# A change to a kernel

A Trainium2 kernel in Tile. Each change is traced through the code before it is run; then its result is given, and at the end why.

## The inputs

From the reference program:

~~~python
D_MODEL = 1024
BATCH = 1
SEQ = 512
DEPTH = 1
MIX_WIDTH = 2 * D_MODEL
GROUP_WIDTH = MIX_WIDTH // 4
MEM_LEN = 256
EPS = 1e-6
MOBA_HEADS = 8
MOBA_HEAD_DIM = GROUP_WIDTH // MOBA_HEADS
MOBA_BLOCK = 256
MOBA_TOPK = 3
MOBA_Q_CHUNK = 16
NSA_HEADS = 8
NSA_KV_HEADS = 2
NSA_HEAD_DIM = GROUP_WIDTH // NSA_HEADS
NSA_KV_WIDTH = NSA_KV_HEADS * NSA_HEAD_DIM
NSA_CMP_LEN = 32
NSA_CMP_STRIDE = 16
NSA_CMP_HIDDEN = 128
NSA_SLC_BLOCK = 64
NSA_SLC_TOPK = 16
NSA_WINDOW = 512
NSA_Q_CHUNK = 64
RET_HEADS = 4
RET_KEY_DIM = 64
RET_VAL_DIM = GROUP_WIDTH // RET_HEADS
RET_QK_WIDTH = RET_HEADS * RET_KEY_DIM
RET_CHUNK = 128
MEM_HEADS = 4
MEM_HEAD_DIM = GROUP_WIDTH // MEM_HEADS
IN_SPLITS = (
    GROUP_WIDTH, GROUP_WIDTH, GROUP_WIDTH,
    GROUP_WIDTH,
    NSA_KV_WIDTH, NSA_KV_WIDTH,
    NSA_KV_WIDTH, NSA_KV_WIDTH,
    NSA_KV_WIDTH, NSA_KV_WIDTH,
    3 * NSA_HEADS,
    RET_QK_WIDTH, RET_QK_WIDTH, GROUP_WIDTH,
    GROUP_WIDTH,
    MIX_WIDTH,
)
def setup_inputs(seed: int = 0) -> dict:
    key = jax.random.key(seed)
    ks = jax.random.split(key, 16)
    f32 = jnp.float32
    def normal(k, shape, scale):
        return jax.random.normal(k, shape, f32) * scale
    L = DEPTH
    cmp_in = NSA_CMP_LEN * NSA_HEAD_DIM
    return {
        "x": normal(ks[0], (BATCH, SEQ, D_MODEL), 1.0),
        "mem": normal(ks[1], (BATCH, MEM_LEN, D_MODEL), 1.0),
        "pre_norm_g": 1.0 + normal(ks[2], (L, D_MODEL), 0.02),
        "post_norm_g": 1.0 + normal(ks[3], (L, D_MODEL), 0.02),
        "mem_norm_g": 1.0 + normal(ks[4], (L, D_MODEL), 0.02),
        "w_in": normal(ks[5], (L, D_MODEL, IN_COLS), D_MODEL ** -0.5),
        "w_mem_kv": normal(ks[6], (L, D_MODEL, 2 * GROUP_WIDTH), D_MODEL ** -0.5),
        "nsa_pe_k": normal(ks[7], (L, NSA_CMP_LEN, NSA_HEAD_DIM), 0.1),
        "nsa_w1_k": normal(ks[8], (L, cmp_in, NSA_CMP_HIDDEN), cmp_in ** -0.5),
        "nsa_w2_k": normal(ks[9], (L, NSA_CMP_HIDDEN, NSA_HEAD_DIM), NSA_CMP_HIDDEN ** -0.5),
        "nsa_pe_v": normal(ks[10], (L, NSA_CMP_LEN, NSA_HEAD_DIM), 0.1),
        "nsa_w1_v": normal(ks[11], (L, cmp_in, NSA_CMP_HIDDEN), cmp_in ** -0.5),
        "nsa_w2_v": normal(ks[12], (L, NSA_CMP_HIDDEN, NSA_HEAD_DIM), NSA_CMP_HIDDEN ** -0.5),
        "ret_gn_g": 1.0 + normal(ks[13], (L, GROUP_WIDTH), 0.02),
        "w_out": normal(ks[14], (L, MIX_WIDTH, D_MODEL), MIX_WIDTH ** -0.5),
    }
def setup_inputs(seed=0):
    import zlib
    import numpy as np
    out = dict(_drawn_inputs(seed))
    spreads = {}
    factors = {'post_norm_g': 13.1,
     'mem_norm_g': 8.0,
     'nsa_pe_k': 64.0,
     'nsa_pe_v': 17.305,
     'ret_gn_g': 22.099,
     'nsa_w1_k': 8.0,
     'nsa_w2_k': 8.0,
     'nsa_w1_v': 3.174}
    for name, (base, spread) in spreads.items():
        noise = np.random.default_rng([zlib.crc32(name.encode()), seed]).standard_normal(out[name].shape)
        drawn = base * np.exp(spread * noise) if base else spread * noise
        out[name] = __import__('jax').numpy.asarray(drawn.astype(out[name].dtype))
    for name, factor in factors.items():
        out[name] = (out[name] * factor).astype(out[name].dtype)
    return out
~~~

## The kernel

This version passes the check below. Parts that the changes do not touch are left out, as marked.

~~~python
import math
from contextlib import ExitStack
import numpy as np
import concourse.bass as bass
import concourse.tile as tile
from concourse import mybir
F32 = mybir.dt.float32
F32R = mybir.dt.float32r
AF = mybir.ActivationFunctionType
ALU = mybir.AluOpType
AX = mybir.AxisListType
PSUM = bass.MemoryType.PSUM
S = 512
D = 1024
NEG = -3.0e38
EPS = 1e-6
COLS = {}
_o = 0
for _n, _w in (("mq", 512), ("mk", 512), ("mv", 512), ("nq", 512), ("nkc", 128), ("nvc", 128), ("nks", 128),
               ("nvs", 128), ("nkw", 128), ("nvw", 128), ("gate", 24), ("rq", 256), ("rk", 256), ("rv", 512),
               ("cq", 512), ("z", 2048)):
    COLS[_n] = (_o, _w)
    _o += _w
def _win(name, a=0, b=None):
    o, w = COLS[name]
    return ("w_in", o + a, o + (w if b is None else b))
JOBS = [
    ("NV", [_win("nvs", 0, 64), _win("nvw", 0, 64), _win("nvs", 64, 128), _win("nvw", 64, 128), _win("gate")]),
# ... lines 29 to 37 stand in the diff
    ("BV0", [_win("mv", 0, 256)]),
    ("BQK0", [_win("mq", 0, 128), _win("mk", 0, 128)]),
    ("BQK1", [_win("mq", 128, 256), _win("mk", 128, 256)]),
    ("BV1", [_win("mv", 256, 512)]),
    ("BQK2", [_win("mq", 256, 384), _win("mk", 256, 384)]),
    ("BQK3", [_win("mq", 384, 512), _win("mk", 384, 512)]),
    ("ZR0", [_win("z", 1024, 1280)]), ("ZR1", [_win("z", 1280, 1536)]),
    ("MK0", [("w_mem", 0, 256)]), ("MK1", [("w_mem", 256, 512)]),
    ("MV0", [("w_mem", 512, 768)]), ("MV1", [("w_mem", 768, 1024)]),
    ("CQ0", [_win("cq", 0, 256)]), ("CQ1", [_win("cq", 256, 512)]),
    ("RQ", [_win("rq")]), ("RK", [_win("rk")]),
    ("RV0", [_win("rv", 0, 256)]), ("RV1", [_win("rv", 256, 512)]),
# ... lines 50 to 54 left out
def _pieces():
    table, off = {}, 0
    for name, spec in JOBS:
        if isinstance(spec, str):
# ... lines 59 to 67 left out
def pack_weights(w_in, w_mem, w1_k, w1_v, w_out):
    src = {"w_in": w_in.reshape(8, 128, -1), "w_mem": w_mem.reshape(8, 128, -1)}
# ... lines 70 to 85 left out
def shape_constants():
# ... lines 87 to 94 left out
    consts = np.concatenate([cmask, rmask, cmpm], axis=1).astype(np.float32)
# ... lines 96 to 100 left out
    for sign, f in ((1, 1.0), (-1, 0.125)):
        dec = (grow ** sign * f)[:, :, None]
        for fn in (np.cos, np.sin):
            t = (fn(ang)[:, None, :] * dec).reshape(4, 128, 4, 32).transpose(1, 0, 2, 3)
            tabs.append(t.reshape(128, 512))
    return ident, consts, np.concatenate(tabs, axis=1).astype(np.float32)
def small_params(pe_k, pe_v, w2_k, w2_v):
    pes = []
    for pe in (pe_k, pe_v):
        t = pe.reshape(16, 2, 64).transpose(2, 1, 0).reshape(64, 32)
        pes.append(np.concatenate([t, t], axis=0))
# ... lines 112 to 127 stand in the diff
    sb = ctx.enter_context(tc.tile_pool(name="sb", bufs=1))
    psum = ctx.enter_context(tc.tile_pool(name="ps", bufs=1, space=PSUM))
    def bank(tag):
        tag = BANKS[tag]
        return psum.tile([128, 512], F32, name="b" + tag, tag="b" + tag, bufs=PS_BUFS[tag])
    def t_(shape, dt, tag, bufs=1):
        return sb.tile(shape, dt, name=tag, tag=tag, bufs=bufs)
    def mm(out, a, b, first, last):
        PE.matmul(out, a, b, start=first, stop=last)
    def cost(n):
        return max(107, 0.4235 * n)
    free = list(range(SLOTS))
    def grab(n):
        while len(free) < n:
            yield ("wait", lambda: len(free) >= n)
        return [free.pop(0) for _ in range(n)]
    def slot(i, shape, dt):
        return sb.tile(shape, dt, name=f"R{i}", tag=f"R{i}", bufs=1)
    done = set()
    pending = []
    acc = {"g": 0.0, "a": 0.0, "r": 1.0, "G": 0.0, "hold": 0.0}
    def later(name):
        pending.append((acc["G"] + LATER, name))
    def need(*names):
# ... lines 152 to 162 stand in the diff
    cmask, rmask = consts[:, 0:128], consts[:, 128:256]
    cmpm = consts[:, 256:384].rearrange("p (i n) -> p i n", i=4)
    pe_cols = (small[:, 0:32], small[:, 32:64])
    w2raw = small[:, 64:256]
    DVE.memset(eps, EPS)
    plist, pindex = [], {}
    def plan(*names):
        for i in range(len(PIECES[names[0]])):
            for name in names:
                pindex[name, i] = len(plist)
                plist.append((name, i))
    raw, wt = {}, {}
    state = {"load": 0, "split": 0}
    def load_to(i):
        while state["load"] <= min(i, len(plist) - 1):
# ... lines 178 to 181 left out
            src = io["w"][off:off + 128 * n].rearrange("(p f) -> p f", p=128)
            for c in (slice(0, 560), slice(560, 1120)) if j == 0 else (slice(0, n),):
                nc.sync.dma_start(raw[j][:, c], src[:, c])
            state["load"] += 1
    def split_to(i):
        while state["split"] <= min(i, len(plist) - 1):
# ... lines 188 to 192 left out
            eng = DVE if (name in ("MK0", "MK1", "MV0", "MV1") and k == 1) else POOL
# ... lines 194 to 200 left out
                        {"P": POOL, "V": DVE}[he].tensor_copy(w[:, 0, c], raw[j][:, c])
                    {"P": POOL, "V": DVE}[le].tensor_tensor(w[:, 1, c], raw[j][:, c], w[:, 0, c].bitcast(F32),
                                                            op=ALU.subtract)
# ... lines 204 to 215 left out
    def split_rows(H, L, ps, scale=None):
# ... lines 217 to 225 left out
        ACT.activation(junk, xt, AF.Square, accum_out=st[:, 0:1])
        ACT.activation(st[:, 1:2], st[:, 0:1], AF.Sqrt, bias=eps, scale=1.0 / D)
        DVE.reciprocal(st[:, 0:1], st[:, 1:2])
    def x_columns(t, xt):
        for c in range(2):
# ... lines 231 to 234 left out
            src = pT.rearrange("p (k q) -> p k q", k=4)
# ... lines 236 to 250 left out
    def mem_scale(ids):
# ... lines 252 to 255 left out
        for t in range(2):
            DVE.tensor_scalar(mem_x[t], mem_x[t], mst[t][:, 0:1], None, op0=ALU.mult)
            yield 0
    def mem_columns():
        ids = yield from grab(4)
        mem_ids["x"] = ids
        for k2 in range(4):
            mt = slot(ids[k2], [128, 2, 2, 256], F32R)
            for k in range(2):
                kt = 2 * k2 + k
                pT = bank("T")
                for t in range(2):
                    PE.transpose(pT[:, 128 * t:128 * t + 128], mem_x[t][:, 128 * kt:128 * kt + 128], ident)
                H, L = mt[:, 0, k, :], mt[:, 1, k, :]
                memT.append((H, L))
                ACT.activation(H, pT[:, 0:256], AF.Copy, scale=mem_g[:, kt:kt + 1])
                DVE.scalar_tensor_tensor(L, pT[:, 0:256], mem_g[:, kt:kt + 1], H.bitcast(F32),
# ... lines 273 to 282 stand in the diff
    qtiles, ktiles, vtiles = {}, {}, {}
    def q_pair(keys, ps, scale, sid):
        t = slot(sid, [128, 2, 512], F32R)
        for a in range(2):
            r, o = slice(64 * a, 64 * a + 64), slice(64 - 64 * a, 128 - 64 * a)
            q = t[:, a, :]
            ACT.activation(q[r], ps[r], AF.Copy, scale=scale)
            DVE.scalar_tensor_tensor(q[o], ps[r], scale, q[r].bitcast(F32), op0=ALU.mult, op1=ALU.subtract)
            qtiles[keys[a]] = q
    def k_pair(keys, ps, sids):
        ks = [slot(i, [128, 2, 512], F32R) for i in sids]
        rows = [slice(0, 64), slice(64, 128)]
        for a in range(2):
            ACT.copy(ks[a][rows[a], 0, :], ps[rows[a]])
            DVE.tensor_tensor(ks[a][rows[a], 1, :], ps[rows[a]], ks[a][rows[a], 0, :].bitcast(F32), op=ALU.subtract)
        for a in range(2):
            DVE.tensor_copy(ks[a][rows[1 - a]], ks[a][rows[a]].bitcast(F32))
            ktiles[keys[a]] = ks[a]
    def h_cols(kt):
# ... lines 302 to 304 left out
    def dim_job(name, cols, N, evac):
        ps = [bank("G") for _ in range(2)]
        for pi in range(2):
            w = piece(name, pi)
            for m in range(2):
                for k in range(4):
                    kt = 4 * pi + k
                    H, L = cols(kt)
                    c = slice(256 * k + 128 * m, 256 * k + 128 * m + 128)
                    mm(ps[m][:, :N], w[:, 0, c], H, kt == 0, False)
                    mm(ps[m][:, :N], w[:, 0, c], L, False, False)
                    mm(ps[m][:, :N], w[:, 1, c], H, False, kt == 7)
                    yield 3 * cost(N)
                if pi == 1:
                    evac(m, ps[m])
                    yield 0
        later(name)
    def tok_tile(name, cols, t, n, evac, ahead=2, then=None):
        ps = bank("G")
        tk = slice(128 * t, 128 * t + 128)
        for pi in range(2):
            w = piece(name, pi, max(ahead - pi, 0))
            for k in range(4):
                kt = 4 * pi + k
                H, L = cols(kt)
# ... lines 330 to 342 left out
    def v_evac(sids):
        vs = [slot(i, [128, 2, 4, 128], F32R) for i in sids]
        def evac(t, ps):
            for a in range(2):
                src = ps[:, 128 * a:128 * a + 128].rearrange("p (h d) -> p h d", h=2)
                split_rows(vs[a][:, :, t, 0:64], vs[a][:, :, t, 64:128], src)
        return vs, evac
    def nv_evac(sids):
        vs, base = v_evac(sids)
        def evac(t, ps):
            base(t, ps)
            DVE.tensor_copy(gates[:, t, :], ps[:, 256:280])
            if t == 3:
                gt = gates.rearrange("p t c -> p (t c)")
                ACT.activation(gt, gt, AF.Exp, scale=-1.0)
                DVE.tensor_scalar(gt, gt, 2.0, 2.0, op0=ALU.mult, op1=ALU.add)
                DVE.reciprocal(gt, gt)
        return vs, evac
    mk, mv, cq = {}, {}, {}
    def mk_evac(h0, sid):
        tile_ = slot(sid, [128, 2, 2, 256], F32R)
        def evac(m, ps):
            mk[h0 + m] = tile_[:, m]
            split_rows(tile_[:, m, 0, :], tile_[:, m, 1, :], ps[:, 0:256])
        return evac
    def mv_evac(c0, tiles):
        def evac(t, ps):
            mv[t] = tiles[t]
            c = slice(c0, c0 + 256)
            split_rows(tiles[t][:, 0, c], tiles[t][:, 1, c], ps[:, 0:256])
        return evac
    def cq_evac(h0, sids):
        def evac(m, ps):
            q = slot(sids[m], [128, 2, 512], F32R)
            cq[h0 + m] = q
            split_rows(q[:, 0, :], q[:, 1, :], ps, 128.0 ** -0.5)
        return evac
    cmp_f, cmp_hid = {}, {}
    def nkvc_evac(sids):
        def evac(m, ps):
            f = slot(sids[m], [128, 16, 64], F32)
            f4 = f.rearrange("p k (g n) -> p k g n", g=2)
            DVE.memset(f4[:, :, :, 31:32], 0.0)
            tmp = t_([128, 512], F32, "P", PB)
            ACT.copy(tmp, ps)
            pv = tmp.rearrange("p (n c) -> p c n", c=16)
            pe = pe_cols[m].rearrange("p (r k) -> p r k", r=2)
            for g in range(2):
                gs = slice(64 * g, 64 * g + 64)
                for r in range(2):
                    for hf in range(2):
                        ks = slice(8 * hf, 8 * hf + 8)
                        DVE.tensor_tensor(f4[64 * r:64 * r + 64, ks, g, 0:31], pv[gs, r::2, hf:hf + 31],
                                          pe[gs, r, ks][:, :, None].to_broadcast([64, 8, 31]), op=ALU.add)
            cmp_f[m] = (f, sids[m])
        return evac
    def cmp_split(m):
        f, sid = cmp_f[m]
        ids = yield from grab(2)
# ... lines 402 to 408 left out
    def with_cmp(job, name, m):
        ps = None
        fs, ids = cmp_f[m]
        for c in range(2):
            for _ in range(8):
                yield next(job)
            w = piece(name, c)
            if ps is None:
                ps = bank("C")
            for k in range(8):
                mm(ps[:, 0:256], fs[c][:, k, :, :], w[:, :, 128 * k:128 * k + 128], c + k == 0, c + k == 8)
                yield 109
        yield from job
        tmp = t_([64, 256], F32, "P", PB)
        ACT.copy(tmp, ps[64:128, 0:256])
        DVE.tensor_tensor(tmp, ps[0:64, 0:256], tmp, op=ALU.add)
        cmp_hid[m] = t_([64, 128], F32, f"chid{m}")
        DVE.tensor_tensor(cmp_hid[m], tmp[:, 0:128], tmp[:, 128:256], op=ALU.add)
        free.extend(ids)
    def ride(job, rider, start=2, every=3):
        for n, y in enumerate(job):
            yield y
            if n >= start and (n - start) % every == 0:
                r = next(rider, None)
                while isinstance(r, tuple):
                    yield r
                    r = next(rider, None)
                if r:
                    yield r
        yield from rider
    cz, vcz, cids = [], [], []
    def cmp_second():
        ids = yield from grab(2)
# ... lines 442 to 461 left out
        for g in range(2):
            src = b[:, 64 + 32 * g:96 + 32 * g][:, None, :].to_broadcast([128, 4, 32])
# ... lines 464 to 475 left out
        src = b[:, 0:64].rearrange("p (g n) -> p g n", g=2)
        split_rows(z[:, :, 0, 96:128], z[:, :, 1, 96:128], src)
        yield 963
        for j in range(4):
            r = slice(32 * j, 32 * j + 32)
            src = b[r, 64:192].rearrange("p (g d) -> p g d", g=2)
# ... lines 482 to 484 left out
    ptc = {}
    def cmp_scores(g):
        ids = yield from grab(1)
        ptc[g] = (slot(ids[0], [128, 2, 512], F32R), ids[0])
# ... lines 489 to 505 left out
        st = t_([128, 2, 16], F32, "cst", 2)
# ... lines 507 to 529 left out
    def rq_evac(which, sids):
# ... lines 531 to 534 left out
        def evac(t, ps):
            cos = rtab[which][:, 0, t, :].rearrange("p (h c) -> p h c", h=4)
            sin = rtab[which][:, 1, t, :].rearrange("p (h c) -> p h c", h=4)
            src = ps[:, 0:256].rearrange("p (h s c) -> p h s c", h=4, s=2)
            a = rrot[which][:, t]
            b = t_([128, 4, 2, 32], F32, "P", PB)
            DVE.tensor_tensor(a[:, :, 0, :], src[:, :, 0, :], cos, op=ALU.mult)
            DVE.tensor_tensor(a[:, :, 1, :], src[:, :, 0, :], sin, op=ALU.mult)
            DVE.tensor_tensor(b[:, :, 0, :], src[:, :, 1, :], sin, op=ALU.mult)
            DVE.tensor_tensor(b[:, :, 1, :], src[:, :, 1, :], cos, op=ALU.mult)
            DVE.tensor_tensor(a[:, :, 0, :], a[:, :, 0, :], b[:, :, 0, :], op=ALU.subtract)
            DVE.tensor_tensor(a[:, :, 1, :], a[:, :, 1, :], b[:, :, 1, :], op=ALU.add)
        return evac
    def r_transpose(which, sids):
        for pr in range(2):
# ... lines 550 to 554 left out
            if which == 0:
                q_pair(keys, pT, 1.0, sids[pr])
            else:
                k_pair(keys, pT, sids[2 * pr:2 * pr + 2])
            yield 436
    rv = {}
    def rv_evac(c, sids):
        for a in range(2):
            rv[2 * c + a] = slot(sids[a], [128, 4, 2, 128], F32R)
        def evac(t, ps):
            for a in range(2):
                v = rv[2 * c + a]
                split_rows(v[:, t, 0, :], v[:, t, 1, :], ps[:, 128 * a:128 * a + 128])
        return evac
    og = {}
    ys, xres, pg, oH = [], [], [], []
    def og_tile(k):
        pos = OUT_ORDER.index(k)
        if pos < 8:
            if not oH:
                oH.extend(t_([128, 8, 512], F32R, n) for n in ("hH", "hL"))
            H, L = oH[0][:, pos, :], oH[1][:, pos, :]
        else:
            ids = yield from grab(1)
            o = slot(ids[0], [128, 2, 512], F32R)
            H, L = o[:, 0, :], o[:, 1, :]
# ... lines 581 to 601 stand in the diff
        nc.sync.dma_start(p, io["post_g"].to_broadcast([128, 1024]))
        pg.append(p)
        for t in range(4):
            xr = t_([128, 1024], F32, "PTH" if t % 2 == 0 else "PTL", 2)
# ... lines 606 to 626 stand in the diff
                if k not in og and (f"O{k}" in done or k in OUT_ORDER[2 * pi:2 * pi + 2]):
                    yield from need(f"O{k}")
                    yield from og_tile(k)
            if pi >= tail:
                continue
            for t in range(4):
                yield from out_piece(c, ps, t, pi)
# ... lines 634 to 644 stand in the diff
        done.add(f"O{k}")
    class Unit:
        npv = 4
        def __init__(u, needs, q, k, v, vh, gate, first, last, cmp_head, out, half, zneed, U, frees=()):
            u.needs, u.q, u.k, u.v, u.vh, u.gate, u.U = needs, q, k, v, vh, gate, U
            u.first, u.last, u.cmp_head, u.out, u.half, u.zneed, u.frees = first, last, cmp_head, out, half, zneed, frees
        def score(u, i, low):
            w = 128 * (i + 1)
            qc = slice(128 * i, 128 * i + 128)
            q, k = qtiles[u.q], ktiles[u.k]
            s = bank("S")
            mm(s[:, :w], q[:, qc], k[:, 0, :w], True, False)
            mm(s[:, :w], q[:, qc], k[:, 1, :w], False, True)
            DVE.tensor_tensor(s[:, qc], s[:, qc], cmask, op=ALU.add)
            st = t_([128, 3], F32, "st", 8)
            DVE.tensor_reduce(st[:, 0:1], s[:, :w], axis=AX.X, op=ALU.max, negate=True)
            p = t_([128, 512], F32, "P", PB)
            ACT.activation(p[:, :w], s[:, :w], AF.Exp, bias=st[:, 0:1], accum_out=st[:, 1:2])
            low()
            DVE.reciprocal(st[:, 2:3], st[:, 1:2])
            if u.gate is None:
                POOL.tensor_scalar(p[:, :w], p[:, :w], st[:, 2:3], 0.5, op0=ALU.mult, op1=ALU.mult)
            else:
                POOL.tensor_scalar(p[:, :w], p[:, :w], st[:, 2:3], gates[:, i, u.gate:u.gate + 1],
                                   op0=ALU.mult, op1=ALU.mult)
            return p, 2 * cost(w)
        def trans(u, i, p):
# ... lines 672 to 678 left out
            src = pT[:, :128 * n].rearrange("p (a b) -> p a b", a=n)
            dst = slice(i, i + 3 * i + 1, 3)
            H, L = u.ptH[:, dst, :], u.ptL[:, dst, :]
# ... lines 682 to 713 left out
    class MemUnit:
# ... lines 715 to 732 left out
        def trans(u, i, p):
# ... lines 734 to 739 left out
            src = pT[:, 0:256].rearrange("p (a b) -> p a b", a=2)
            qc = slice(128 * i, 128 * i + 128)
            H, L = u.ptH[:, :, qc], u.ptL[:, :, qc]
# ... lines 743 to 762 left out
        ps, queue, finals = {}, [], []
# ... lines 764 to 799 left out
    def ret_stream():
# ... lines 801 to 806 left out
        for m in range(len(seq) + 2):
            if m < len(seq):
# ... lines 809 to 818 left out
                src = s[:, :n].rearrange("p (a b) -> p a b", b=128)
# ... lines 820 to 825 left out
            if m >= 2:
# ... lines 827 to 842 left out
                if i == 3:
# ... lines 844 to 846 left out
                    DVE.tensor_reduce(st, o, axis=AX.X, op=ALU.add)
                    DVE.tensor_scalar(st, st, 1.0 / 128, None, op0=ALU.mult)
                    DVE.tensor_tensor(o, o, st[:, :, None].to_broadcast([128, 4, 128]), op=ALU.subtract)
                    for c in range(4):
                        sq = t_([128, 128], F32, "P", PB)
                        ACT.activation(sq, o[:, c, :], AF.Square, accum_out=rvar[:, h, c:c + 1])
        rv_ = rvar.rearrange("p h i -> p (h i)")
        ACT.activation(rv_, rv_, AF.Sqrt, bias=eps, scale=1.0 / 128)
        DVE.reciprocal(rv_, rv_)
        DVE.tensor_scalar(rv_, rv_, 0.5, None, op0=ALU.mult)
        for h in range(4):
            DVE.tensor_tensor(oret[h], oret[h], rvar[:, h, :][:, :, None].to_broadcast([128, 4, 128]), op=ALU.mult)
        yield 3000
        for h in range(4):
            pT = bank("T")
            for i in range(4):
                PE.transpose(pT[:, 128 * i:128 * i + 128], oret[h][:, i, :], ident)
            DVE.scalar_tensor_tensor(zo[8 + h], pT, gn_g[:, h:h + 1], zo[8 + h], op0=ALU.mult, op1=ALU.mult)
            done.add(f"O{8 + h}")
            if h % 2:
                free.append(oids[h // 2])
            yield 436
    ret_ids = {}
    nsa_ids, moba_ids, mem_ids = {}, {}, {}
# ... lines 871 to 878 stand in the diff
        nsa_ids["v"] = nid
        for t in range(4):
            if t < 3:
                prologue_norm(t + 1)
            yield from tok_tile("NV", h_cols, t, 280, evac, 1 if t < 2 else 2,
                                (lambda: x_columns(t + 1, xx[t + 1])) if t < 3 else None)
        done.add("NV")
        mx = mem_load(mraw)
        ids = yield from grab(2)
        yield from ride(dim_job("NKVC", h_cols, 512, nkvc_evac(ids)), mem_rstd(mx), 4, 4)
        free.extend(mraw)
        yield from cmp_split(0)
        q0 = yield from grab(2)
# ... lines 892 to 908 stand in the diff
            vs, evac = v_evac(ids)
            for a in range(2):
                vtiles["b", 2 * c + a] = vs[a]
                moba_ids[2 * c + a] = [ids[a]]
            yield from tok_job(f"BV{c}", h_cols, 4, 256, evac)
        def bqk(p, ids):
            moba_ids[p] += ids
            def evac(m, ps):
                keys = [("b", 2 * p), ("b", 2 * p + 1)]
                if m == 0:
                    q_pair(keys, ps, 0.125, ids[0])
                else:
                    k_pair(keys, ps, ids[1:])
            yield from dim_job(f"BQK{p}", h_cols, 512, evac)
        def mem_k(ids):
            mem_ids["kv"] = list(ids)
            for c in range(2):
                yield from dim_job(f"MK{c}", m_cols, 256, mk_evac(2 * c, ids[c]))
        def mem_v(ids):
            mem_ids["kv"] += ids
            mvt = [slot(i, [128, 2, 512], F32R) for i in ids]
            for c in range(2):
                yield from tok_job(f"MV{c}", m_cols, 2, 256, mv_evac(256 * c, mvt))
            free.extend(mem_ids["x"])
        def cqs(c, ids):
            mem_ids[c] = ids
            yield from dim_job(f"CQ{c}", h_cols, 512, cq_evac(2 * c, ids))
        tabs = []
        def r_q(ids):
            tabs.append(ids[:2])
            ret_ids["q"] = ids[2:]
            yield from tok_job("RQ", h_cols, 4, 256, rq_evac(0, ids[:2]))
        def r_k(ids):
            tabs.append(ids[:2])
            ret_ids["k"] = ids[2:]
            yield from ride(tok_job("RK", h_cols, 4, 256, rq_evac(1, ids[:2])), r_transpose(0, ret_ids["q"]), 4, 10)
            free.extend(tabs[0])
        def r_v0(ids):
            ret_ids["v"] = list(ids)
            yield from ride(tok_job("RV0", h_cols, 4, 256, rv_evac(0, ids)), r_transpose(1, ret_ids["k"]), 4, 10)
            free.extend(tabs[1])
        def r_v1(ids):
# ... lines 951 to 957 stand in the diff
            (["BQK2"], 3, lambda ids: bqk(2, ids)),
            (["BQK3"], 5, lambda ids: ride(bqk(3, ids[:3]), mem_scale(ids[3:]))),
            ("mem", 4, None),
            (["MK0", "MK1"], 2, mem_k),
            (["MV0", "MV1"], 2, mem_v),
            (["CQ0"], 2, lambda ids: cqs(0, ids)),
            (["CQ1"], 2, lambda ids: cqs(1, ids)),
            (["RQ"], 4, r_q),
            (["RK"], 6, r_k),
            (["RV0"], 2, r_v0),
            (["RV1"], 2, r_v1),
# ... lines 969 to 981 stand in the diff
                    if not zs:
# ... lines 983 to 1003 stand in the diff
            g = h // 4
# ... lines 1005 to 1016 stand in the diff
        for h in range(8):
            fr = (lambda h=h: moba_ids[h // 2]) if h % 2 else ()
            moba.append(Unit([f"BQK{h // 2}", f"BV{h // 4}"], ("b", h), ("b", h), ("b", h // 2), h % 2, None, True,
                             True, None, h // 2, h % 2, "SB", [None], fr))
        mem = []
        for h in range(4):
            fr = (lambda h=h: mem_ids[h // 2] + (mem_ids["kv"] if h == 3 else [])) if h % 2 else ()
            mem.append(MemUnit(h, fr))
        def mark(r):
            yield ("ratio", r)
        moba[0].needs.append(lambda: mark(RATIO[1]))
        mem[0].needs.append(lambda: mark(RATIO[2]))
        yield from softmax_stream(units + moba + mem)
        done.add("SOFTMAX")
        yield ("ratio", RATIO[3])
        yield from ret_stream()
    xx = []
    pre_g = []
    def prologue_norm(t):
        st = t_([128, 4], F32, "nst", 4)
        junk = slot(SLOTS - 1 - t % 2, [128, 1024], F32)
        if t == 0:
            for c in range(2):
                ACT.activation(junk[:, halves[c]], xx[0][:, halves[c]], AF.Square, accum_out=st[:, c:c + 1])
                DVE.tensor_scalar(st[:, c:c + 1], st[:, c:c + 1], 1.0 / D, EPS * (1 - c), op0=ALU.mult, op1=ALU.add)
            ACT.activation(st[:, 2:3], st[:, 1:2], AF.Sqrt, bias=st[:, 0:1])
            DVE.reciprocal(st[:, 0:1], st[:, 2:3])
        else:
            row_rstd(xx[t], junk, st)
        for c in range(2):
            x = xx[t][:, halves[c]]
            DVE.scalar_tensor_tensor(x, x, st[:, 0:1], pre_g[c], op0=ALU.mult, op1=ALU.mult)
    plan("NV")
    ACT.activation(ssy[:, 0, 0:1], eps, AF.Sqrt)
    ones = t_([128, 128], F32, "ones")
    POOL.memset(ones, 1.0)
    wu = t_([128, 512], F32R, "P", PB)
    POOL.memset(wu.bitcast(F32), 0.0)
    prow = t_([1, 1024], F32, "prow")
# ... lines 1056 to 1064 stand in the diff
            t = int(what[1])
            xt = t_([128, 1024], F32, "PTH" if t % 2 == 0 else "PTL", 2)
            for c in halves if t == 0 else (slice(0, 1024),):
                nc.sync.dma_start(xt[:, c], io["x"][128 * t:128 * t + 128, c])
            xx.append(xt)
    wps = bank("S")
    for _ in range(WARM[0]):
        mm(wps, wu[:, 0:128], wu, True, True)
    for c in range(2):
        pre_g.append(bank("U"))
        PE.matmul(pre_g[c], ones[0:1, :], prow[:, halves[c]], start=True, stop=True)
    for _ in range(WARM[1]):
        mm(wps, wu[:, 0:128], wu, True, True)
    nc.sync.dma_start(small, io["small"])
    nc.sync.dma_start(consts, io["consts"])
    mraw = [free.pop(0), free.pop(0)]
# ... lines 1081 to 1084 left out
    streams = {"g": g_stream(), "a": a_stream()}
    wait = {"g": None, "a": None}
    def ready(s):
        if s not in streams:
            return False
        if s == "a" and acc["G"] < acc["hold"] and "g" in streams and (wait["g"] is None or wait["g"]()):
            return False
        if wait[s] is not None and not wait[s]():
            return False
        if wait[s] is not None:
            wait[s] = None
            ahead = acc["g"] - acc["a"] * acc["r"]
            if s == "a" and ahead > 0:
                acc["a"] = acc["g"] / acc["r"]
            elif s == "g" and ahead < 0:
                acc["g"] = acc["a"] * acc["r"]
        return True
    while streams:
# ... lines 1103 to 1108 stand in the diff
        assert g or a, (len(free), sorted(done))
        s = "a" if a and (not g or acc["a"] * acc["r"] <= acc["g"]) else "g"
        try:
            y = next(streams[s])
        except StopIteration:
            del streams[s]
            continue
        if not isinstance(y, tuple):
            acc[s] += y
            if s == "g":
                acc["G"] += y
        elif y[0] == "wait":
            wait[s] = y[1]
        elif y[0] == "hold":
            acc["hold"] = acc["G"] + y[1]
        else:
            acc.update(g=0.0, a=0.0, r=y[1])
def _inputs(x, mem, pre_norm_g, post_norm_g, mem_norm_g, w_in, w_mem_kv, nsa_pe_k, nsa_w1_k, nsa_w2_k,
# ... lines 1127 to 1129 left out
    return {
        "x": np.ascontiguousarray(a["x"][0]),
        "mem": np.ascontiguousarray(a["mem"][0]),
        "pre_g": np.ascontiguousarray(a["pre_norm_g"][0:1]),
# ... lines 1134 to 1141 left out
def kernel(**inputs):
# ... lines 1143 to 1145 left out
    arrays, io = {}, {}
    for name, a in _inputs(**inputs).items():
        arrays[f"in_{name}"] = a
        io[name] = nc.dram_tensor(f"in_{name}", a.shape, mybir.dt.from_np(a.dtype), kind="ExternalInput").ap()
    io["out"] = nc.dram_tensor("out_0", (S, D), F32, kind="ExternalOutput").ap()
# ... lines 1151 to 1155 left out
~~~

## The check

Each version is built for the chip and then run in the instruction-level simulator with its race detector on. The run must end, and the outputs must be finite and agree with the reference within bounds. A version can fail by a data race, a semaphore race, a deadlock, NaN or inf, wrong values, a read of memory that it has not written, or a refusal by the build. The simulator fills memory that was never written with NaN and refuses most reads of bytes that still belong to an earlier tile. Tile gives a tile its slot at its first write; tiles of one tag take their slots in the order in which the code first writes them, while other ready work may be reordered; a deadlock over slots is found when the kernel is built.

## Change 1, to the kernel above

~~~diff
--- before.py
+++ after.py
@@ -29,9 +29,9 @@
     ("NKVC", [_win("nkc"), _win("nvc")]),
     ("NQ0", [_win("nq", 0, 256)]),
     ("CMPK", "w1_k"),
-    ("NKSW", [_win("nks"), _win("nkw")]),
+    ("NKQ0", [_win("nks", 0, 64), _win("nkw", 0, 64), _win("nq", 256, 384)]),
     ("CMPV", "w1_v"),
-    ("NQ1", [_win("nq", 256, 512)]),
+    ("NKQ1", [_win("nks", 64, 128), _win("nkw", 64, 128), _win("nq", 384, 512)]),
     ("ZN0", [_win("z", 512, 768)]), ("ZN1", [_win("z", 768, 1024)]),
     ("ZB0", [_win("z", 0, 256)]), ("ZB1", [_win("z", 256, 512)]),
     ("ZM0", [_win("z", 1536, 1792)]), ("ZM1", [_win("z", 1792, 2048)]),
@@ -112,16 +112,21 @@
     return np.concatenate(pes + [w2_k, w2_k, w2_v], axis=1)
 TILE = dict(schedule_with_timeline_sim=True, auto_bufs=True)
 RAWB, WB, PB = 3, 4, 5
-SLOTS = 14
+SLOTS = 22
 PS_BUFS = {"S": 2, "T": 2, "U": 2, "G": 2}
 BANKS = {"S": "S", "T": "T", "U": "U", "G": "G", "C": "U"}
 OUT_BANKS = ("GGUU", "SSTT")
 DT, DV = 3, 2
+FINISH = "PPP"
+RIDE = {0: (2, 4), 1: (1, 3), 6: (1, 3), 7: (1, 3)}
+LAST_BANK = "G"
+LAST_PARTS = (("V", 0, 384), ("P", 384, 640), ("V", 640, 1024))
 LATER = 5000
 WARM = (1, 0)
+SMALLQ = lambda nc: nc.scalar
 DMA_ORDER = "p x0 f x1 w0 w1 x2 x3"
 FIRST_ENG = ("APAPAPAP", "APAPAPAP")
-RATIO = (1.9, 2.0, 2.0, 1.3)
+RATIO = (1.7, 2.5, 2.0, 1.3)
 def hybrid_kernel(ctx, tc, io):
     nc = tc.nc
     PE, ACT, DVE, POOL = nc.tensor, nc.scalar, nc.vector, nc.gpsimd
@@ -152,11 +157,11 @@
         for n in names:
             if n not in done:
                 yield ("wait", lambda n=n: n in done)
-    keep = t_([128, 649], F32, "keep")
+    keep = t_([128, 665], F32, "keep")
     first, consts, eps = keep[:, 0:140], keep[:, 140:524], keep[:, 524:525]
     gates = keep[:, 525:621].rearrange("p (t c) -> p t c", t=4)
     mst = [keep[:, 621 + 2 * t:623 + 2 * t] for t in range(2)]
-    ssy = keep[:, 625:633].rearrange("p (t c) -> p t c", t=4)
+    ssy = keep[:, 649:665].rearrange("p (t c) -> p t c", t=4)
     rvar = keep[:, 633:649].rearrange("p (h i) -> p h i", h=4)
     small = t_([128, 256], F32, "small")
     ident, mem_g, gn_g = first[:, 0:128], first[:, 128:136], first[:, 136:140]
@@ -273,10 +278,12 @@
                                          op0=ALU.mult, op1=ALU.subtract)
                 yield 218
         free.extend(mem_ids["tmp"])
-    zo = {}
-    def z_evac(k0):
+    zo, zslot = {}, {}
+    def z_evac(k0, sid):
+        pair = slot(sid, [128, 2, 512], F32)
+        zslot[k0 // 2] = sid
         def evac(m, ps):
-            zo[k0 + m] = t_([128, 512], F32, f"zo{k0 + m}")
+            zo[k0 + m] = pair[:, m, :]
             ACT.activation(zo[k0 + m], ps, AF.Tanh, scale=0.5)
             DVE.scalar_tensor_tensor(zo[k0 + m], zo[k0 + m], 1.0, ps, op0=ALU.add, op1=ALU.mult)
         return evac
@@ -581,21 +588,23 @@
         ACT.copy(H, zo[k])
         POOL.tensor_tensor(L, zo[k], H.bitcast(F32), op=ALU.subtract)
         og[k] = (H, L)
-    def y_evac(c, t, src):
-        cs = slice(512 * c, 512 * c + 512)
+        if k ^ 1 in og:
+            free.append(zslot[k // 2])
+    def y_evac(t, src, a, b, k):
         junk = t_([128, 512], F32, "P", PB)
-        ACT.activation(junk, src, AF.Square, accum_out=ssy[:, t, c:c + 1])
-        DVE.tensor_tensor(ys[t][:, cs], src, pg[0][:, cs], op=ALU.mult)
-    def finish(t):
-        st = t_([128, 2], F32, "fst", 4)
-        DVE.tensor_reduce(st[:, 0:1], ssy[:, t, :], axis=AX.X, op=ALU.add)
-        ACT.activation(st[:, 1:2], st[:, 0:1], AF.Sqrt, bias=eps, scale=1.0 / D)
-        DVE.reciprocal(st[:, 0:1], st[:, 1:2])
-        for hf in range(2):
-            cs = slice(512 * hf, 512 * hf + 512)
-            DVE.scalar_tensor_tensor(ys[t][:, cs], ys[t][:, cs], st[:, 0:1], xres[t][:, cs],
-                                     op0=ALU.mult, op1=ALU.add)
-            nc.sync.dma_start(io["out"][128 * t:128 * t + 128, cs], ys[t][:, cs])
+        ACT.activation(junk[:, :b - a], src, AF.Square, accum_out=ssy[:, t, k:k + 1])
+        DVE.tensor_tensor(ys[t][:, a:b], src, pg[0][:, a:b], op=ALU.mult)
+    def mean_part(t, ks):
+        if len(ks) > 1:
+            DVE.tensor_tensor(ssy[:, t, 0:1], ssy[:, t, 0:1], ssy[:, t, 1:2], op=ALU.add)
+        DVE.tensor_scalar(ssy[:, t, 0:1], ssy[:, t, 0:1], 1.0 / D, EPS, op0=ALU.mult, op1=ALU.add)
+    def finish(t, k, parts):
+        ACT.activation(ssy[:, t, 3:4], ssy[:, t, k:k + 1], AF.Sqrt, bias=ssy[:, t, 0:1], scale=1.0 / D)
+        DVE.reciprocal(ssy[:, t, 3:4], ssy[:, t, 3:4])
+        for eng, a, b in parts:
+            {"P": POOL, "V": DVE}[eng].scalar_tensor_tensor(
+                ys[t][:, a:b], ys[t][:, a:b], ssy[:, t, 3:4], xres[t][:, a:b], op0=ALU.mult, op1=ALU.add)
+            nc.sync.dma_start(io["out"][128 * t:128 * t + 128, a:b], ys[t][:, a:b])
     def out_prepare():
         ids = yield from grab(5)
         p = slot(ids[0], [128, 1024], F32)
@@ -606,21 +615,25 @@
             nc.sync.dma_start(xr, io["x"][128 * t:128 * t + 128, :])
             xres.append(xr)
             ys.append(slot(ids[1 + t], [128, 1024], F32))
-    def out_piece(c, ps, t, pi):
+    def out_piece(c, ps, t, pi, half=None):
         w = piece(f"OUT{c}", pi)
         tk = slice(128 * t, 128 * t + 128)
         for k in range(2):
             kt = 2 * pi + k
             H, L = og[OUT_ORDER[kt]]
-            cs = slice(512 * k, 512 * k + 512)
-            mm(ps[t], H[:, tk], w[:, 0, cs], kt == 0, False)
-            mm(ps[t], H[:, tk], w[:, 1, cs], False, False)
-            mm(ps[t], L[:, tk], w[:, 0, cs], False, kt == 15)
-            yield 3 * 216
+            for hf in ((0, 1) if half is None else (half,)) if isinstance(ps[t], list) else (None,):
+                cs = slice(512 * k, 512 * k + 512) if hf is None else slice(512 * k + 256 * hf, 512 * k + 256 * hf + 256)
+                o = ps[t] if hf is None else ps[t][hf]
+                mm(o, H[:, tk], w[:, 0, cs], kt == 0, False)
+                mm(o, H[:, tk], w[:, 1, cs], False, False)
+                mm(o, L[:, tk], w[:, 0, cs], False, kt == 15)
+                yield 3 * (216 if hf is None else 108)
     def out_job(c):
         if c == 0:
             yield from need("SOFTMAX")
         ps = [bank(b) for b in OUT_BANKS[c]]
+        if c == 1:
+            ps[3] = [ps[3][:, 0:256], bank(LAST_BANK)[:, 0:256]]
         tail = 8 if c == 0 else 6
         for pi in range(8):
             for k in OUT_ORDER[2 * pi:min(2 * pi + 4, 16)]:
@@ -634,11 +647,20 @@
         if not ys:
             yield from out_prepare()
         for t in range(4):
-            for pi in range(tail, 8):
-                yield from out_piece(c, ps, t, pi)
-            y_evac(c, t, ps[t])
-            if c == 1:
-                finish(t)
+            parts = (None,) if c == 0 or t < 3 else (0, 1)
+            for hf in parts:
+                for pi in range(tail, 8):
+                    yield from out_piece(c, ps, t, pi, hf)
+                if hf is None:
+                    y_evac(t, ps[t], 512 * c, 512 * c + 512, c)
+                else:
+                    y_evac(t, ps[t][hf], 512 + 256 * hf, 768 + 256 * hf, 1 + hf)
+                    if hf == 0:
+                        mean_part(t, (0, 1))
+            if c == 0 and t < 3:
+                mean_part(t, (0,))
+            elif c == 1:
+                finish(t, 1 if t < 3 else 2, LAST_PARTS if t == 3 else ((FINISH[t], 0, 512), (FINISH[t], 512, 1024)))
     o_tiles = {}
     def finish_pair(k):
         POOL.tensor_tensor(zo[k], zo[k], o_tiles[k], op=ALU.mult)
@@ -871,8 +893,7 @@
     def g_stream():
         plan("NKVC")
         plan("NQ0", "CMPK")
-        plan("NKSW", "CMPV")
-        plan("NQ1")
+        plan("NKQ0", "CMPV")
         nid = yield from grab(2)
         vs, evac = nv_evac(nid)
         vtiles["n", 0], vtiles["n", 1] = vs
@@ -892,17 +913,22 @@
         yield from with_cmp(dim_job("NQ0", h_cols, 512, lambda m, ps: q_pair(
             [("n", 2 * m), ("n", 2 * m + 1)], ps, 0.125, q0[m])), "CMPK", 0)
         yield from cmp_split(1)
-        kk = yield from grab(4)
-        yield from with_cmp(dim_job("NKSW", h_cols, 512, lambda m, ps: k_pair(
-            [("n", 2 * m), ("n", 2 * m + 1)], ps, kk[2 * m:2 * m + 2])), "CMPV", 1)
-        nsa_ids["q0"], nsa_ids["k"] = q0, kk
-        q1 = yield from grab(2)
-        nsa_ids["q1"] = q1
-        def z_job(n, rider=None):
+        nsa_ids["q0"] = q0
+        def nkq(g, ids):
+            nsa_ids["k", g], nsa_ids["q1", g] = ids[:2], ids[2:]
+            def evac(m, ps):
+                if m == 0:
+                    k_pair([("n", g), ("n", 2 + g)], ps, ids[:2])
+                else:
+                    q_pair([("n", 4 + 2 * g), ("n", 5 + 2 * g)], ps, 0.125, ids[2])
+            return dim_job(f"NKQ{g}", h_cols, 512, evac)
+        ids = yield from grab(3)
+        yield from with_cmp(nkq(0, ids), "CMPV", 1)
+        def z_job(n, ids, rider=None):
             grp, c = "NBMR"[n // 2], n % 2
             k0 = {"N": 4, "B": 0, "M": 12, "R": 8}[grp]
-            job = dim_job(f"Z{grp}{c}", h_cols, 512, z_evac(k0 + 2 * c))
-            yield from ride(job, rider, 1, 3) if rider else job
+            job = dim_job(f"Z{grp}{c}", h_cols, 512, z_evac(k0 + 2 * c, ids[0]))
+            yield from ride(job, rider, *RIDE[n]) if rider else job
             if c:
                 done.add("S" + grp)
         def bv(c, ids):
@@ -951,7 +977,8 @@
             ret_ids["v"] += ids
             yield from tok_job("RV1", h_cols, 4, 256, rv_evac(1, ids))
         main = [
-            (["BV0"], 2, lambda ids: bv(0, ids)),
+            (["NKQ1"], 3, lambda ids: nkq(1, ids)),
+            (["BV0"], 2, lambda ids: ride(bv(0, ids), cmp_scores(1), 1, 6)),
             (["BQK0"], 3, lambda ids: bqk(0, ids)),
             (["BQK1"], 3, lambda ids: bqk(1, ids)),
             (["BV1"], 2, lambda ids: bv(1, ids)),
@@ -969,13 +996,15 @@
             (["OUT0"], 0, lambda ids: out_job(0)),
             (["OUT1"], 0, lambda ids: out_job(1)),
         ]
-        zs = [z_job(0, cmp_scores(0)), z_job(1, cmp_scores(1))] + [z_job(n) for n in range(2, 8)]
+        zs = [lambda ids, n=n: z_job(n, ids, (cmp_second(), cmp_scores(0))[n] if n < 2 else None)
+              for n in range(8)]
         znames = [f"Z{g}{c}" for g in "NBMR" for c in range(2)]
         def pick():
+            print("PICK", round(acc["G"]), "free", len(free), main[0][:2] if main else None, len(zs))
             while main or zs:
                 if zs and (len(zs) > 6 or not main or len(free) < main[0][1]):
                     plan(znames[len(znames) - len(zs)])
-                    return 0, lambda ids, z=zs.pop(0): z
+                    return 1, zs.pop(0)
                 names, n, body = main.pop(0)
                 if names == "mem":
                     rider = mem_columns()
@@ -983,21 +1012,19 @@
                         return 0, lambda ids: rider
                     plan(znames[len(znames) - len(zs)])
                     zs.pop(0)
-                    return 0, lambda ids, k=7 - len(zs): z_job(k, rider)
+                    return 1, lambda ids, k=7 - len(zs): z_job(k, ids, rider)
                 for name in names:
                     plan(name)
                 return n, body
             return None
         job = pick()
-        yield from ride(dim_job("NQ1", h_cols, 512, lambda m, ps: q_pair(
-            [("n", 4 + 2 * m), ("n", 5 + 2 * m)], ps, 0.125, q1[m])), cmp_second(), 2, 4)
         while job:
             n, body = job
             ids = yield from grab(n)
             job = pick()
             yield from body(ids)
     def a_stream():
-        yield from need("NKSW")
+        yield from need("NKQ0")
         yield ("ratio", RATIO[0])
         units = []
         for h in range(8):
@@ -1005,12 +1032,12 @@
             U = [None]
             for b in range(2):
                 fr = ()
-                if h == 3 and b == 1:
-                    fr = lambda: [nsa_ids["v"][0], nsa_ids["k"][0], nsa_ids["k"][2], ptc[0][1]] + nsa_ids["q0"]
-                if h == 7 and b == 1:
-                    fr = lambda: ([nsa_ids["v"][1], nsa_ids["k"][1], nsa_ids["k"][3], ptc[1][1], cids[1]]
-                                  + nsa_ids["q1"])
-                needs = ["NKSW", f"NQ{g}"]
+                if b == 1 and h % 4 == 1:
+                    fr = lambda h=h: [nsa_ids["q0"][0]] if h == 1 else nsa_ids["q1", 0]
+                elif b == 1 and h % 4 == 3:
+                    fr = lambda g=g: (nsa_ids["k", g] + [nsa_ids["v"][g], ptc[g][1]]
+                                      + (nsa_ids["q1", 1] + [cids[1]] if g else [nsa_ids["q0"][1]]))
+                needs = ["NQ0", "NKQ0"] + ["NKQ1"] * g
                 units.append(Unit(needs, ("n", h), ("n", 2 * b + g), ("n", g), b, 3 * h + 1 + b, b == 0, b == 1,
                                   h if b == 1 else None, 4 + h // 2, h % 2, "SN", U, fr))
         moba = []
@@ -1056,9 +1083,9 @@
     halves = (slice(0, 512), slice(512, 1024))
     for what in DMA_ORDER.split():
         if what == "p":
-            nc.sync.dma_start(prow, io["pre_g"])
+            SMALLQ(nc).dma_start(prow, io["pre_g"])
         elif what == "f":
-            nc.sync.dma_start(first, io["first"])
+            SMALLQ(nc).dma_start(first, io["first"])
         elif what[0] == "w":
             load_to(int(what[1]))
         else:
@@ -1103,6 +1130,9 @@
         while pending and (pending[0][0] <= acc["G"] or "g" not in streams):
             done.add(pending.pop(0)[1])
         g, a = ready("g"), ready("a")
+        key=(g, a, len(free))
+        if not g and "g" in streams and key!=globals().get("LK"):
+            print("   G waits", round(acc["G"]), "free", len(free)); globals()["LK"]=key
         if not (g or a) and pending:
             done.add(pending.pop(0)[1])
             continue
~~~

### Trace

1. Hunks in order.
- JOBS: `NKSW` and `NQ1` become `NKQ0` and `NKQ1`, each 64+64+128 = 256 columns.
- Constants: `SLOTS` 14→22, plus `FINISH`, `RIDE`, `LAST_BANK`, `LAST_PARTS`, `SMALLQ` and new `RATIO` values.
- `keep` grows 649→665 columns; `ssy` becomes columns 649:665 as [4, 4].
- `z_evac` puts `zo` in an R slot instead of its own tags.
- `og_tile` frees z slots; `y_evac`, `mean_part` and `finish` are rewritten; `out_piece`/`out_job` split t = 3 of OUT1 over a T bank and a G bank.
- `g_stream`: `nkq`, z jobs that take a slot, moved riders, `pick`. `a_stream`: new frees and needs.
- `p` and `f` DMAs move to `nc.scalar`; prints are added.

2. Space. An R slot is 2*512*4 = 4096 bytes. Eight more slots cost 32768 bytes. The removed `zo0`..`zo15` were 16 tiles of 2048 bytes, also 32768. `keep` adds 64 bytes. The hH/hL, PTH and PTL tags do not change, so growth is tiny.

3. Does the column regrouping keep the head mapping? Before, m = 0 (nks) gave keys 0,1 and m = 1 (nkw) gave 2,3. Now `k_pair([("n", g), ("n", 2 + g)], ...)` takes nks of group g in rows 0:64 and nkw of group g in rows 64:128. A unit reads `("n", 2 * b + g)`, the same meaning. For q, NKQ0 carries nq 256:384, heads 4,5, and NKQ1 carries 384:512, heads 6,7; `4 + 2 * g` matches. `nkq` has no yield itself and returns the `dim_job` generator, which both `with_cmp` and `yield from` accept.

4. Are keys present before use? Units of g = 0 need NQ0 and NKQ0; g = 1 adds NKQ1. `later(name)` records exactly those names. `cmp_second` rides Z0 after both `cmp_hid` exist; `cmp_scores(0)` rides Z1; `cmp_scores(1)` rides BV0, behind NKQ1 in `main`. The tuple `(cmp_second(), cmp_scores(0))[n]` builds unused generators that never start. The wait of a unit on `ptc[g]` is in left-out lines; `cmp_scores(0)` sits two jobs behind the K job as before, while `cmp_scores(1)` is later. Nothing printed shows that wait missing.

5. Frees. h = 1, b = 1 frees `q0[0]` (heads 0,1); h = 3 frees k, v, ptc and `q0[1]`; h = 5 frees `nsa_ids["q1", 0]` (heads 4,5); h = 7 frees k, v, ptc, `q1,1` and `cids[1]`. Each q slot's last head is the one named, and the compressed head of that unit needs its scores already made. No id is returned twice: q0 splits 1+1, and each q1 list has one id.

6. z slots. `zslot[k0 // 2] = sid` with k0 even covers k0 and k0+1. `k ^ 1 in og` parses as `(k ^ 1) in og`, so the slot is returned once, after ACT and POOL reads of both halves are emitted. A later R tile then waits for those readers through Tile's release.

7. Can slot grabs starve? At most eight slots are z pairs, leaving 14, the old budget. After BQK0: v 2, q0 2, NKQ0 3, cids 2, z 2, ptc 2, NKQ1 3, BV0 2, BQK0 3 = 21 with nothing freed. The next main job wants 3, so Z2 is picked with one slot. The a stream needs only SN, NKQ1 and ptc to go on, all issued, and returns slots at h = 1, 3, 5, 7. MoBa needs SB (Z2, Z3); pressure around BQK1 and BQK2 picks them. Returns of 4 per MoBa pair then feed the rest. No printed cycle appears, although the exact order depends on the accumulated costs.

8. `RIDE[n]` has keys 0, 1, 6, 7. At the `mem` entry, `k=7 - len(zs)` must be 6 or 7. Rough count: Z0 and Z1 first, Z2 before BQK1, Z3 near BQK2. At BQK3 the four MoBa pairs (16), z's (4) and two scratch slots fill all 22, so `len(free) < 4` picks Z4 and then Z5 unless a pair has returned enough. That leads to k = 6. A KeyError for k = 5 stays possible but is not shown.

9. The junk slot `SLOTS - 1 - t % 2` is 21 or 20. `free` pops from the front; `mraw` takes 0,1 and `nid` 2,3, so during NV nobody else holds 20 or 21.

10. Output sums. For t < 3, OUT0 writes ssy[t,0] and `mean_part(t, (0,))` makes it ss0/D + EPS; OUT1 writes ssy[t,1] and `finish(t, 1)` takes sqrt(ss1/D + that). For t = 3, ssy0 is left raw; half 0 writes ssy1, `mean_part(3, (0, 1))` gives (ss0+ss1)/D + EPS, half 1 writes ssy2 and `finish` uses k = 2. Columns 512:768 and 768:1024 are covered. Column 3 is written by Sqrt before the reciprocal reads it. `LAST_PARTS` 0:384, 384:640, 640:1024 tile the row.

11. Is `ssy` clear of `rvar` (633:649)? It starts at 649, and 16 columns end at 665. Yes.

12. PSUM. OUT1 holds S, S, T, T and one G bank. The G slot it takes may have held one of OUT0's tiles; its first write then waits for the reads of `y_evac` through Tile's release. The two halves of t = 3 start at kt == 0 in different banks, so neither `start` clears the other's bits; the Trainium skill's PSUM page says clearing covers the whole 2 KiB bank. For pi < 6 `half` is None, so both halves run; the tail runs 6,7 per half, ending with kt == 15.

13. Engines. POOL's `scalar_tensor_tensor` in `finish` has `ys`, `xres` and `ssy`, all SBUF, so the ban on GpSimd touching PSUM is not met. The Trainium skill does not say this opcode is refused there. `nc.scalar.dma_start` is an HWDGE queue with no cast or accumulate. `prow` and `first` are read under Tile's tracked dependency.

14. Pieces: pi 6 and 7 of OUT1 are the last two in `plist`, and `WB` = 4 keeps them for the extra half pass. The prints touch only `main[0][:2]`, guarded by `if main`.

15. Weighing. The riskiest new access is the reused G bank in OUT1, closed by OUT0's evacuation ahead of it. The remaining doubts are dynamic: the rider key at `mem` and slot order, where the hand count lands on allowed values. The forecast is a pass.

Verdict before the run: it passes the check (chance of passing: 76 in 100).

### Result

The version was refused by the build.

~~~text
ValueError: I-5874: Engine Pool is invalid for TensorScalarPtr instruction. Must be DVE. A scalar_tensor_tensor runs only on the Vector engine (DVE), and the compiler refuses the program. Use nc.vector.scalar_tensor_tensor
  line 1142, in hybrid_kernel: y = next(streams[s])
  line 1025, in g_stream: yield from body(ids)
  line 663, in out_job: finish(t, 1 if t < 3 else 2, LAST_PARTS if t == 3 else ((FINISH[t], 0, 512), (FINISH[t], 512, 1024)))
  line 605, in finish: {"P": POOL, "V": DVE}[eng].scalar_tensor_tensor(
~~~

## Trying a fix

The build refuses a `scalar_tensor_tensor` on engine Pool, an instruction that it allows on DVE alone; the traceback ends in `finish`, called from `out_job`. Change 1 set this off by replacing the fixed `DVE.scalar_tensor_tensor` with `{"P": POOL, "V": DVE}[eng]`. `FINISH = "PPP"` sends both halves of t = 0, 1 and 2 to Pool, and `LAST_PARTS` sends columns 384:640 of t = 3 there, so every token tile meets the refusal. Step 13 examined only where the operands lie. A repair that keeps Pool's part has to supply `ys * scale + xres` in forms that Pool accepts. Setting the letters to "V" would drop the division of work; two Pool instructions, `tensor_scalar` and `tensor_tensor`, keep it, and `score` and `finish_pair` already run both there. Mending `finish` covers both tables.

~~~diff
--- before.py
+++ after.py
@@ -603,6 +603,10 @@
         DVE.reciprocal(ssy[:, t, 3:4], ssy[:, t, 3:4])
         for eng, a, b in parts:
-            {"P": POOL, "V": DVE}[eng].scalar_tensor_tensor(
-                ys[t][:, a:b], ys[t][:, a:b], ssy[:, t, 3:4], xres[t][:, a:b], op0=ALU.mult, op1=ALU.add)
+            if eng == "P":
+                POOL.tensor_scalar(ys[t][:, a:b], ys[t][:, a:b], ssy[:, t, 3:4], 1.0, op0=ALU.mult, op1=ALU.mult)
+                POOL.tensor_tensor(ys[t][:, a:b], ys[t][:, a:b], xres[t][:, a:b], op=ALU.add)
+            else:
+                DVE.scalar_tensor_tensor(ys[t][:, a:b], ys[t][:, a:b], ssy[:, t, 3:4], xres[t][:, a:b],
+                                         op0=ALU.mult, op1=ALU.add)
             nc.sync.dma_start(io["out"][128 * t:128 * t + 128, a:b], ys[t][:, a:b])
     def out_prepare():
~~~

Pool now gets only instructions that the passing kernel already uses there, in place, on SBUF operands starting at partition 0, though `tensor_tensor` with `add` is new on Pool. The product is written before the residual is added, a rounding of no weight, and no tile or slot is added. The traceback was already inside OUT1, so slot grabs and the rider keys had gone through up to there. What remains is a fault the refusal hid: scheduling over 22 slots, the space total, or the values. Chance of passing: 81 in 100.

The patched version passed the check.

The run confirms that `finish` was the fault: with Pool's part as `tensor_scalar` then `tensor_tensor`, the patched version passes the check, though it was not run on a chip. The patch cures the fault and keeps the division between Pool and DVE; it gives up the single fused instruction on Pool's parts. Setting the "P" letters of `FINISH` and `LAST_PARTS` to "V" is another place to mend.

## Why change 1 failed

The deciding rule comes from the build's message: a `scalar_tensor_tensor` is an instruction for the Vector engine alone, wherever its operands lie. Before the change, `finish` named `DVE.scalar_tensor_tensor` directly, so no letter in a table could choose an engine for it.

On a chip. The build refuses this version, so no program exists and nothing reaches a chip.

On a chip. The build refuses this version, so no program exists and nothing reaches a chip.

The trace in hindsight. Step 13 went wrong. It reached the right call, POOL's `scalar_tensor_tensor` in `finish`, but tested only the memory of the operands, and took the lack of a known refusal for permission.

The printed code gave a warning. POOL carries `tensor_scalar`, `tensor_tensor` and `memset`, while every printed `scalar_tensor_tensor` of the passing kernel is on DVE. That does not prove a refusal, but it left the new pairing of engine and instruction unsupported.

Step 14 is too narrow on the prints: they also read `acc["G"]` and the length of `free`, the first reads the length of `zs`, and the code around the second stores a key in `globals()`. The refusal does not turn on this. Step 15 then named the reused G bank as the riskiest access and omitted this pairing. The traceback answers the doubt over the rider key in step 8: `g_stream` had reached `finish` inside `out_job`, past every z job, without a KeyError. The patched version's pass also settles slot order, since a deadlock over slots would have been found when it was built.

To carry over. When a change moves an instruction to another engine, be it by name or through a table or a constant string, check that the engine accepts that very instruction, not only that its operands lie in reachable memory.
